# A change to a kernel

A Trainium2 kernel in raw Bass. Each change is traced through the code before it is run; then its result is given, and at the end why.

## The inputs

From the reference program:

~~~python
D_MODEL = 1024
BATCH = 1
SEQ = 512
DEPTH = 2
CHUNK = 64
N_MIXERS = 2
HEAD_SIZE = 64
N_HEADS = D_MODEL // HEAD_SIZE
D_FF = 4 * D_MODEL
CONV_WIDTH = 3
D_DECAY_LORA = 64
D_AAA_LORA = 64
D_MV_LORA = 32
D_GATE_LORA = 160
N_CONV_LAYERS = (DEPTH + 1) // 2
N_RWKV_LAYERS = DEPTH // 2
N_VRES = max(N_RWKV_LAYERS - 1, 0)
N_MOD = 6
NORM_EPS = 1e-6
GN_EPS = 64e-5
DEPTH_2 = 1
N_MEM = 256
RET_HEADS = 4
RET_DV = D_MODEL // 2 // RET_HEADS
RET_DK = RET_DV // 2
RET_QK_W = RET_HEADS * RET_DK
RET_V_W = RET_HEADS * RET_DV
DIFF_HEADS = 4
DIFF_DH = D_MODEL // 2 // DIFF_HEADS // 2
DIFF_DV = 2 * DIFF_DH
DIFF_QK_W = DIFF_HEADS * 2 * DIFF_DH
DIFF_V_W = DIFF_HEADS * DIFF_DV
MIX_W = RET_V_W + DIFF_V_W
IN_COLS = 2 * RET_QK_W + 2 * RET_V_W + 2 * DIFF_QK_W + DIFF_V_W
XATTN_HEADS = 4
XATTN_DH = D_MODEL // XATTN_HEADS
D_FF_2 = ((8 * D_MODEL // 3 + 127) // 128) * 128
RET_CHUNK = 128
Q_BLOCK = 128
ROPE_BASE = 10000.0
EPS = 1e-6
_drawn_inputs = setup_inputs
def setup_inputs(seed=0):
    out = dict(first_inputs(seed))
    for name, value in second_inputs(seed + 1).items():
        if name != "x":
            out[name + "_2"] = value
    return out
def setup_inputs(seed=0):
    import zlib
    import numpy as np
    out = dict(_drawn_inputs(seed))
    spreads = {}
    factors = {'rw_w1': 8.0,
     'rw_w2': 8.0,
     'rw_a0': 6.881,
     'rw_a1': 6.792,
     'rw_a2': 6.791,
     'rw_k_k': 2.892,
     'rw_ln_w': 6.559,
     'rw_ln_b': 8.0,
     'ffn1_norm_2': 6.202,
     'mix_norm_2': 3.218,
     'ret_out_norm_2': 8.0,
     'diff_lq1_2': 4.721,
     'diff_lk1_2': 8.0,
     'diff_out_norm_2': 25.355,
     'xattn_norm_2': 8.0,
     'mem_norm_2': 8.0,
     'ffn2_norm_2': 21.338,
     'final_norm_2': 8.016}
    for name, (base, spread) in spreads.items():
        noise = np.random.default_rng([zlib.crc32(name.encode()), seed]).standard_normal(out[name].shape)
        drawn = base * np.exp(spread * noise) if base else spread * noise
        out[name] = __import__('jax').numpy.asarray(drawn.astype(out[name].dtype))
    for name, factor in factors.items():
        out[name] = (out[name] * factor).astype(out[name].dtype)
    return out
~~~

## The kernel

This version passes the check below. Parts that the changes do not touch are left out, as marked.

~~~python
from contextlib import ExitStack
import math
from concourse import mybir
F32 = mybir.dt.float32
F32R = mybir.dt.float32r
U32 = mybir.dt.uint32
ALU = mybir.AluOpType
ACT = mybir.ActivationFunctionType
AX = mybir.AxisListType.X
MUL, ADD, SUB, MAXO = ALU.mult, ALU.add, ALU.subtract, ALU.max
VECS = ["g00", "g01", "g10", "g11", "final_g", "cw0", "cw1", "cw2",
        "mu0", "mu1", "mu2", "mu3", "mu4", "mu5", "w0", "a0", "k_k", "k_a", "r_k", "ln_w", "ln_b",
        "ffn1_norm", "mix_norm", "xattn_norm", "mem_norm", "ffn2_norm", "final_norm",
        "ret_norm", "diff_norm"]
VOFF = {n: 8 * i for i, n in enumerate(VECS)}
NRAW = 4
NSPLIT = 3
# ... lines 18 to 28 stand in the diff
KIND = {n: k for n, k, _, _ in PROJ}
BLOCKS = {n: nb for n, _, nb, _ in PROJ}
DEPTH_K = {n: kc for n, _, _, kc in PROJ}
# ... lines 32 to 40 left out
WANT = pieces()
FIRST = {}
LAST = {}
for _u, _p in enumerate(WANT):
    FIRST.setdefault(_p[0], _u)
    LAST[_p[0]] = _u
HALT = FIRST["gw2"]
WHOLE = [u for n in ("da1", "ga1", "da2", "gb1") for u in range(FIRST[n], LAST[n] + 1)]
SPLIT = [u for u in range(len(WANT)) if u not in WHOLE]
# ... lines 50 to 55 stand in the diff
        if kind == "m":
            mms = [(a, k0 + i, i) for i in range(n)]
            ended = [a] if k0 + n == DEPTH_K[name] else []
        else:
# ... lines 60 to 66 stand in the diff
        self.sems = sems
        self.value = {}
        self.counted = False
# ... lines 70 to 73 left out
    def up(self, sem, *events, by=1):
        self.count[sem] += by
        for e in events:
            self.value[e] = (self.sems[sem], self.count[sem])
        return self.sems[sem], by
    def at(self, *event):
        return self.value[event] if self.counted else (None, 0)
# ... lines 81 to 84 left out
    def wait_ge(self, sem, value):
        if self.eng is not None and self.passed.get(sem.name, 0) < value:
            self.passed[sem.name] = value
            self.eng.wait_ge(sem, value)
class Counted:
    def then_inc(self, sem, by):
        return self
# ... lines 92 to 96 left out
class Banks:
    def __init__(self):
        self.place = {}
# ... lines 100 to 102 left out
        self.before = {}
        self.held = set()
    def take(self, key, hold=False):
# ... lines 106 to 111 left out
        earlier, self.before[b], self.place[key] = self.before.get(b), key, b
        return b, earlier
    def take_two(self, key, hold=False):
# ... lines 115 to 118 left out
        earlier = [self.before[i] for i in (b, b + 1) if i in self.before]
        self.before[b] = self.before[b + 1] = key
        self.place[key] = b
# ... lines 122 to 127 stand in the diff
SC = -math.exp(-0.5)
LAMBDA_INIT = 0.8 - 0.6 * math.exp(-0.3 * 0)
MIXES = [(3, 0), (1, "d"), (4, "a"), (5, "g"), (2, 0), (0, 1)]
MIXED = [t + f for f in range(8) for t in (8, 16)] + list(range(24, 32))
# ... lines 132 to 134 left out
    at = [[] for _ in range(25)]
# ... lines 136 to 145 left out
    for hf, i in enumerate([10, 14]):
# ... lines 147 to 206 left out
    at = [[] for _ in range(30)]
# ... lines 208 to 232 left out
    at[13] = [("inverse", "ret")] + at[13] + [("spread", "ret", 0), ("spread", "ret", 1)]
    at[14] += [("spread", "ret", 2), ("spread", "ret", 3)]
    at[17] += [("root", "diff"), ("inverse", "diff")]
    at[18] = [("spread", "diff", hh) for hh in range(3)] + at[18] + [("out", 2)]
    at[19] += [("out", 3), ("out", 4), ("root", "last")]
    at[20] = [("inverse", "last")] + at[20] + [("out", 5), ("out", 6)]
# ... lines 239 to 250 left out
    at = [[] for _ in range(20)]
# ... lines 252 to 263 left out
RESIDUAL = {"cw_out": ("x0", "c", "m0"), "mw2_0a": ("c", "c2", None), "mw2_0b": ("c2", "r", "r"),
            "w_o": ("back", "m", "m1"), "mw2_1a": ("m", "m2", None), "mw2_1b": ("m2", "fg", "fg"),
            "f1d": ("f1", "at", "at"), "w_out": ("at", "xa", "xa"), "wo": ("xa", "f2", "f2"),
            "f2d": ("f2", "end", "end")}
# ... lines 268 to 270 left out
def build(nc, D, out):
    ctx = ExitStack()
    with ctx:
# ... lines 274 to 281 left out
        S = Signals({n: ctx.enter_context(nc.semaphore("s_" + n)) for n in names})
        B = Banks()
        ps = ctx.enter_context(nc.psum_tensor("ps", [128, 8, 512], F32))
        X = sb("X", [128, 8, 512])
        GH = sb("GH", [128, 2, 512])
        vec = sb("vec", [128, 8 * len(VECS)])
        ident = sb("ident", [128, 128])
        bones = sb("bones", [128, 128])
        cen = sb("cen", [128, 128])
        ones = sb("ones", [128, 128])
# ... lines 292 to 295 left out
        coef = sb("coef", [128, 8])
# ... lines 297 to 302 left out
        r4 = sb("r4", [128, 8])
# ... lines 304 to 307 left out
        RG = SQ + 8192
        WK = RG + 40960
# ... lines 310 to 312 left out
        sqt = [sqa[:, 0], sqa[:, 1]]
        acc, rstd = sqa[:, 2], sqa[:, 3]
        raw_ = at_("raw", RG, [128, NRAW, 1024])
        WHs = at_("WHs", RG + 16384, [128, NSPLIT, 1024], F32R)
        WLs = at_("WLs", RG + 16384 + 4096 * NSPLIT, [128, NSPLIT, 1024], F32R)
        HH = at_("HH", WK, [128, 8, 512], F32R)
        HL = at_("HL", WK + 16384, [128, 8, 512], F32R)
        HID = at_("HID", WK + 32768, [128, 2, 22, 512], F32R)
        tmp_ = at_("tmp", WK + 122880, [128, 4, 512])
        cbc = at_("cbc", WK + 131072, [128, 1024])[:, :]
        ada = at_("ada", WK + 98304, [128, NADA, 1024])
        ada1 = at_("ada1", WK + 32768, [128, 16, 1024])
        HM = at_("HM", WK + 32768, [128, 2, 16, 512], F32R)
        cvt = at_("cvt", WK + 49152, [128, 2 * 528 + 2 * 512])
        HP = at_("HP", WK, [128, 8 * 513])
        MX = [[at_("M%d%s" % (i, n), WK + 16416 + 32768 * i + 16384 * j, [128, 8, 512], F32R) for j, n in enumerate("HL")]
# ... lines 329 to 354 left out
        H8 = HP[:, 0:4096].rearrange("p (f t) -> p f t", t=512)
        L, R = LR[:, 0], LR[:, 1]
        K, V, A = KVA[:, 0], KVA[:, 1], KVA[:, 2]
        one = eps6[:, 0:1]
# ... lines 359 to 382 left out
        mA, mR, m1 = [over(msk[:, 64 * i:64 * i + 64], 4) for i in (0, 1, 3)]
# ... lines 384 to 396 left out
        half = lambda u: slice(64 * u, 64 * u + 64)
# ... lines 398 to 410 left out
        hm = lambda k: (HM[:, 0, k], HM[:, 1, k])
        hid = lambda k: (HID[:, 0, k], HID[:, 1, k])
        xm = lambda i: (lambda k: (MX[i][0][:, k], MX[i][1][:, k]))
        def vc(name, f, w=1):
            return vec[:, VOFF[name] + f:VOFF[name] + f + w]
        def md(layer, j, f):
            u = layer * 48 + j * 8 + f
            return mod[:, u:u + 1]
        def gate(name, m):
            g = GATE[name]
            return md(*g, m) if isinstance(g, tuple) else g
        def gains(name):
            return fg1 if GAINS[name] == "fg1" else vc(GAINS[name], 0, 8)
        def taken(*key):
            return ps[:, B.place[key]]
# ... lines 426 to 429 left out
        def pe_program(pe, on):
            def bank(*key, hold=False):
                b, earlier = B.take(key, hold)
                if earlier is not None:
                    on.wait_ge(*S.at("free", *earlier))
                return ps[:, b]
# ... lines 436 to 450 left out
            def spread(tag, col=0, part="rb"):
                o = bank(part, tag)
                on.wait_ge(*S.at("rec", tag))
                for c in range(col, col + 4):
                    w = r4[:, c:c + 1].to_broadcast([128, 128])
                    t = pe.matmul(o[:, 128 * (c - col):128 * (c - col) + 128], w, ident[:, :], start=True, stop=True)
                t.then_inc(*S.up("mm_norm", ("full", part, tag)))
            def norm(tag):
                total(tag)
                spread(tag)
                if tag in TWICE:
# ... lines 462 to 470 stand in the diff
                    for i, (m, k, c) in enumerate(mms):
                        if k == 0:
                            o[m] = bank(name, m, hold=True)[:, 0:n]
                        hi, lo = x(k)
                        w = slice(128 * c, 128 * c + 128)
                        on.wait_ge(*S.at(*high(ready(k))))
# ... lines 477 to 500 left out
                    for m in ended:
                        B.release((name, m))
                    if after:
                        after(u - FIRST[name])
            def turn(o, x, events, sem, cols=4):
# ... lines 506 to 526 stand in the diff
            norm("r")
            def raw(u):
                on.wait_ge(*S.at("raw", u))
                return raw_[:, u % NRAW]
# ... lines 531 to 574 left out
            def ready(c, f):
                on.wait_ge(*S.at("l", f))
                on.wait_ge(*S.at("a2", f))
                on.wait_ge(*S.at("K2", f))
                on.wait_ge(*S.at("R", f))
# ... lines 580 to 748 left out
            for x in SCAN:
# ... lines 750 to 765 left out
                if x[0] == "bonus" and x[2] == 1:
                    f = x[1]
                    on.wait_ge(*S.at("bn", f))
                    o = bank("bonus", f)
                    pe.matmul(o, bones[:, :], sqt[f % 2], start=True, stop=True).then_inc(*S.up("mm_scan", ("full", "bonus", f)))
                if x[0] == "group":
# ... lines 772 to 780 stand in the diff
            def norm_within(tag):
                def after(i):
# ... lines 783 to 944 left out
            def recall_in(first):
                def mid(i, place, places):
# ... lines 947 to 956 left out
        def act_program(act, on):
            weights = [0]
            warmed = [0]
            def ahead(u, limit):
                while weights[0] < min(u + AHEAD + 1, limit):
# ... lines 962 to 976 left out
                    act.activation(WHs[:, SLOT[v], 0:n], raw_[:, v % NRAW, 0:n], ACT.Copy).then_inc(*S.up("w_hi", ("hi", v)))
            def warm(func):
                i = warmed[0]
                warmed[0] += 1
                on.wait_ge(*S.at("eps"))
# ... lines 982 to 990 stand in the diff
                    for m in ended:
                        if evac:
                            evac(m)
            def root(tag):
                on.wait_ge(*S.at("full", "norm", tag))
                on.wait_ge(*S.at("eps"))
                act.activation(r4[:, 0:4], taken("norm", tag)[:, 0:4], ACT.Sqrt, scale=1.0 / 1024,
                               bias=one).then_inc(*S.up("a_norm", ("root", tag), ("free", "norm", tag)))
            def spread(tag, o=rstd):
                part = "rb2" if tag in TWICE else "rb"
                on.wait_ge(*S.at("full", part, tag))
                act.activation(o, taken(part, tag), ACT.Copy).then_inc(*S.up("a_norm", ("rstd", tag), ("free", part, tag)))
            def norm(tag):
                root(tag)
                spread(tag)
            def norm_within(tag):
                def after(i):
# ... lines 1008 to 1016 left out
            def residual(name):
                def evac(m):
                    _, to, tag = RESIDUAL[name]
                    if not tag:
                        return
                    if m == 0:
                        warm(ACT.Sqrt)
                    on.wait_ge(*S.at("X", to, m))
                    square(tag, m, X[:, m])
                    if name in GAINS:
                        act.activation(HH[:, m], X[:, m], ACT.Identity,
                                       scale=gains(name)[:, m:m + 1]).then_inc(*S.up("a_in", ("HH", tag, m)))
                    if name == "mw2_1b":
                        if m:
                            on.wait_ge(*S.at("acc2", m - 1))
                        act.activation(r1, X[:, m], ACT.Square, scale=vc("final_g", m)).then_inc(*S.up("a_norm", ("sq2", m)))
                return evac
            def shifted(tag, layer, j, f):
                on.wait_ge(*S.at("t", tag, f))
# ... lines 1036 to 1051 stand in the diff
            shifted("a", 0, 0, 0)
            spread("a")
            shifted("a", 0, 0, 1)
            ahead(-1, HALT)
            def conv(n):
                j, what = n // 3, n % 3
                if what == 0:
                    on.wait_ge(*S.at("full", "cw_in", n))
                    if j >= 2:
                        on.wait_ge(*S.at("u", j - 2))
                    act.activation(cg[j % 2], taken("cw_in", n), ACT.Copy).then_inc(*S.up("a_evac", ("cg", j), ("free", "cw_in", n)))
                if what == 2:
# ... lines 1064 to 1070 stand in the diff
                    if m >= 4:
                        on.wait_ge(*S.at("mlo", name, m - 4))
                    act.activation(tmp_[:, m % 4], taken(name, m), ACT.Relu).then_inc(*S.up("a_evac", ("relu", name, m), ("free", name, m)))
                    on.wait_ge(*S.at("relu", name, m))
# ... lines 1075 to 1091 stand in the diff
                mu, i, f = *MIXES[t // 8], t % 8
                on.wait_ge(*S.at("hs", f))
                on.wait_ge(*S.at("omu"))
                if t // 8 == 4:
                    on.wait_ge(*S.at("used", LAST["wv"]))
                dst = ML[i][:, f] if t // 8 in (0, 4) else MW[i][:, f]
                act.activation(dst, H[:, f, 1:513], ACT.Identity,
                               scale=omu[:, 8 * mu + f:8 * mu + f + 1]).then_inc(*S.up("a_mix", ("mixa", t)))
# ... lines 1100 to 1124 left out
            def copied(name, key, dst):
                def evac(m):
# ... lines 1127 to 1145 left out
            def gated(j):
                def evac(m):
# ... lines 1148 to 1225 left out
            def group_norm(c, part):
# ... lines 1227 to 1233 left out
                if part == "root":
                    on.wait_ge(*S.at("full", "gsum", c))
                    act.activation(ur[:, 16 * c:16 * c + 16], taken("gsum", c)[:, 0:16], ACT.Sqrt, scale=1.0 / 64,
                                   bias=eps6[:, 1:2]).then_inc(*S.up("a_scan", ("gr", c), ("free", "gsum", c)))
# ... lines 1238 to 1264 left out
            for m in range(8):
                if m in (2, 4):
# ... lines 1267 to 1273 stand in the diff
                    root("fg")
                    on.wait_ge(*S.at("ms2"))
                    act.activation(r4[:, 4:8], r4[:, 4:8], ACT.Sqrt, scale=1.0 / 1024, bias=one).then_inc(*S.up("a_norm", ("root2",)))
                    warm(ACT.Sigmoid)
# ... lines 1278 to 1281 left out
            def ffn(n, tag):
# ... lines 1283 to 1287 left out
                def evac(m):
# ... lines 1289 to 1302 left out
            def attend(what, *x):
# ... lines 1304 to 1338 left out
                if what == "share":
# ... lines 1340 to 1344 left out
                    act.activation(EB[n % 5][0][:, 0:w], EB[n % 5][0][:, 0:w], ACT.Copy,
                                   scale=stat[:, 4 * e0 + 3:4 * e0 + 4]).then_inc(*S.up("a_attn", ("d0", n)))
# ... lines 1347 to 1381 left out
                if what == "msum":
                    on.wait_ge(*S.at("full", "norm", "mem"))
                    act.activation(r4[:, 0:2], taken("norm", "mem")[:, 0:2], ACT.Sqrt, scale=1.0 / 1024,
                                   bias=one).then_inc(*S.up("a_norm", ("root", "mem"), ("free", "norm", "mem")))
# ... lines 1386 to 1450 left out
        def dve_program(dve, on):
            weights = [0]
            ada_next = [16]
            def ahead(u, limit):
                while weights[0] < min(u + AHEAD + 1, limit):
                    v = weights[0]
                    weights[0] += 1
                    if v in POOLED or v in WHOLE:
                        continue
                    s, n = SLOT[v], 128 * WANT[v][4]
# ... lines 1461 to 1469 stand in the diff
                    for m in ended:
                        if evac:
                            evac(m)
            def dot(u, tile):
                on.wait_ge(*S.at("ada", u))
                on.wait_ge(*S.at("cs", 1))
                dve.tensor_tensor_reduce(tile, tile, cbc, 1.0, 0.0, MUL, ADD, mod[:, u:u + 1]).then_inc(*S.up("v_mod", ("dot", u)))
                on.wait_ge(*S.at("dot", u))
            def ada_step(i=0):
# ... lines 1479 to 1486 left out
            def inverse(tag):
                on.wait_ge(*S.at("root", tag))
                dve.reciprocal(r4[:, 0:4], r4[:, 0:4]).then_inc(*S.up("v_norm", ("rec", tag)))
            def norm_within(tag):
                def after(i):
# ... lines 1492 to 1499 left out
                    dve.tensor_copy(acc[:, 0:n], sqt[0][:, 0:n]).then_inc(*S.up("v_norm", ("acc", tag, f)))
                else:
                    on.wait_ge(*S.at("acc", tag, f - 1))
                    dve.tensor_tensor(acc[:, 0:n], acc[:, 0:n], sqt[f % 2][:, 0:n], ADD).then_inc(*S.up("v_norm", ("acc", tag, f)))
            def residual(name):
                def evac(m):
                    of, to, tag = RESIDUAL[name]
# ... lines 1507 to 1524 left out
                            dve.tensor_copy(acc2, r1).then_inc(*S.up("v_norm", ("acc2", m)))
                        else:
                            on.wait_ge(*S.at("acc2", m - 1))
                            dve.tensor_tensor(acc2, acc2, r1, ADD).then_inc(*S.up("v_norm", ("acc2", m)))
# ... lines 1529 to 1533 left out
                dve.scalar_tensor_tensor(out=dst, in0=X[:, f], scalar=scalar, in1=taken("rb", tag) if at_once else rstd, op0=MUL,
                                         op1=MUL).then_inc(*S.up("v_norm", ("t", tag, f), *free))
            def shifted_by_norm(tag, f):
                if f >= 2:
                    on.wait_ge(*S.at("HL", tag, f - 2))
                scaled(tag, f, sqt[f % 2], coef[:, f:f + 1])
            def shifted(tag, layer, j, f):
                on.wait_ge(*S.at("HH", tag, f))
                dve.scalar_tensor_tensor(out=HL[:, f], in0=sqt[f % 2], scalar=md(layer, j, f), in1=HH[:, f].bitcast(F32), op0=ADD,
                                         op1=SUB).then_inc(*S.up("v_in", ("HL", tag, f)))
            def coefficients(tag, layer, j, gname):
                on.wait_ge(*S.at("mod", 6 * layer + j))
                on.wait_ge(*S.at("mod", 6 * layer + j + 1))
                dve.scalar_tensor_tensor(out=coef[:, 0:8], in0=mod[:, layer * 48 + (j + 1) * 8:layer * 48 + (j + 2) * 8], scalar=1.0,
                                         in1=vc(gname, 0, 8), op0=ADD, op1=MUL).then_inc(*S.up("v_mod", ("coef", tag)))
                on.wait_ge(*S.at("coef", tag))
# ... lines 1550 to 1552 left out
            def first_sum(f, g, done):
                on.wait_ge(*S.at("sq", "a", g))
                on.wait_ge(*done)
                dve.tensor_tensor(H8[:, f], H8[:, f], H8[:, g], ADD).then_inc(*S.up("v_norm", ("acc", "a", g)))
            def first_dot(u):
                on.wait_ge(*S.at("vec"))
                dot(u, ada1[:, u])
                if u < 8:
                    dve.tensor_tensor(mod[:, u:u + 1], mod[:, u:u + 1], adab[:, u:u + 1], ADD).then_inc(*S.up("v_mod", ("col", u)))
                else:
                    on.wait_ge(*S.at("gb"))
                    f = u - 8
                    dve.scalar_tensor_tensor(out=coef[:, f:f + 1], in0=mod[:, u:u + 1], scalar=vc("g00", f), in1=oka[:, f:f + 1], op0=MUL,
                                             op1=ADD).then_inc(*S.up("v_mod", ("coef", "a", f)))
# ... lines 1567 to 1572 stand in the diff
                shifted("a", 0, 0, f)
                if f < 7:
                    first_dot(1 + f)
# ... lines 1576 to 1587 stand in the diff
            first_dot(8)
# ... lines 1589 to 1597 stand in the diff
                if what == 0 and j == 0:
                    on.wait_ge(*S.at("full", "cw_in", 0))
                    for u in uu:
                        dve.memset(u[:, 0:2], 0.0).then_inc(*S.up("v_evac", ("upad",)))
                if what == 1:
# ... lines 1603 to 1616 left out
                    dve.scalar_tensor_tensor(out=cv[c], in0=uu[i][:, 2:514], scalar=vc("cw2", j), in1=cv[c], op0=MUL,
                                             op1=ADD).then_inc(*S.up("v_evac", ("z", j)))
                if what == 2:
                    on.wait_ge(*S.at("full", "cw_in", n))
                    on.wait_ge(*S.at("z", j))
                    dve.tensor_tensor(cv[c], cv[c], taken("cw_in", n), MUL).then_inc(*S.up("v_evac", ("zb", j), ("free", "cw_in", n)))
# ... lines 1623 to 1629 stand in the diff
                    on.wait_ge(*S.at("mhi", name, m))
                    dve.tensor_tensor(x, x, x, MUL).then_inc(*S.up("v_evac", ("t2", name, m)))
                    on.wait_ge(*S.at("t2", name, m))
                    dve.tensor_tensor(HM[:, 1, m], x, HM[:, 0, m].bitcast(F32), SUB).then_inc(*S.up("v_in", ("mlo", name, m)))
# ... lines 1634 to 1655 stand in the diff
            dve.memset(H[:, :, 0:1], 0.0).then_inc(*S.up("v_mix", ("pad",)))
            for i in range(6):
                dve.tensor_scalar(omu[:, 8 * i:8 * i + 8], vc("mu%d" % i, 0, 8), -1.0, 1.0, MUL, ADD).then_inc(*S.up("v_mix", ("omu",)))
            dve.tensor_scalar(oka[:, :], vc("k_a", 0, 8), -1.0, 1.0, MUL, ADD).then_inc(*S.up("v_mix", ("oka",)))
# ... lines 1660 to 1688 left out
            def copied(name, key, dst):
                def evac(m):
                    if m % 2 == 0:
                        on.wait_ge(*S.at("full", name, m))
                        dve.tensor_copy(dst[:, m], taken(name, m)).then_inc(*S.up("v_evac", (key, m), ("free", name, m)))
# ... lines 1694 to 1887 left out
            for n in range(9):
                if n in (3, 5):
                    ahead(FIRST["w_o"] - 2 + n // 2, len(WANT))
                if n < 8:
                    on.wait_ge(*S.at("G", n))
                    on.wait_ge(*S.at("o", 3, n // 4 * 4))
                    dve.tensor_tensor(YT[:, n], YT[:, n], K[:, n], MUL).then_inc(*S.up("v_evac", ("og", n)))
# ... lines 1895 to 1901 stand in the diff
            mlp(1)
            def norms_within(i):
                ra, rb = r4[:, 0:4], r4[:, 4:8]
                if i == 0:
                    inverse("fg")
                    on.wait_ge(*S.at("rec", "fg"))
                    dve.tensor_tensor(rb, ra, ra, MUL).then_inc(*S.up("v_norm", ("rr",)))
                    on.wait_ge(*S.at("rr"))
                    on.wait_ge(*S.at("full", "norm", "fg2"))
                    dve.tensor_tensor(rb, rb, taken("norm", "fg2")[:, 0:4], MUL).then_inc(*S.up("v_norm", ("ms2",), ("free", "norm", "fg2")))
# ... lines 1912 to 1914 left out
                    dve.tensor_tensor(rb, rb, ra, MUL).then_inc(*S.up("v_norm", ("rec", "fg2")))
# ... lines 1916 to 1920 left out
            def ffn(n, tag):
# ... lines 1922 to 1927 left out
                    dve.tensor_tensor(pr[i], pr[i], pr[i - 1], MUL).then_inc(*S.up("v_evac", ("h3", n, j)))
                    on.wait_ge(*S.at("hhi", n, j))
                    dve.tensor_tensor(HID[:, 1, j], pr[i], HID[:, 0, j].bitcast(F32), SUB).then_inc(*S.up("v_in", ("hlo", n, j)))
                def evac(m):
# ... lines 1932 to 1938 left out
                    dve.tensor_tensor(pr[2 * (j % 4) + e], taken(name, m), rstd, MUL).then_inc(*S.up("v_evac", ("pr", n, j, e), ("free", name, m)))
# ... lines 1940 to 2048 left out
                    dve.tensor_tensor(MNs[:, 1, f], MEM[:, f], MNs[:, 0, f].bitcast(F32), SUB).then_inc(*S.up("v_in", ("mnlo", f)))
# ... lines 2050 to 2068 left out
                    dve.tensor_tensor(HL[:, f], sqt[f % 2], HH[:, f].bitcast(F32), SUB).then_inc(*S.up("v_in", ("HL", "xa", f)))
# ... lines 2070 to 2152 left out
        def sp_program(sp, on):
            def weights(first, last):
                for v in range(first, last):
                    name, kind, a, k, n = WANT[v]
                    if KIND[name] in "efg":
                        name, a = (name + "_m", a - WIDE[KIND[name]]) if kind == "m" else (name + "_k", a)
                    src = D[name][a, k] if kind != "m" else D[name][a, :, 128 * k:128 * (k + n)]
                    if v >= NRAW and not HALT <= v < HALT + NRAW:
                        on.wait_ge(*S.at("used" if v - NRAW in WHOLE else "lo", v - NRAW))
                    sp.dma_start(raw_[:, v % NRAW, 0:128 * n], src).then_inc(*S.up("w_raw%d" % (v % NRAW), ("raw", v), by=16))
# ... lines 2163 to 2177 stand in the diff
            weights(HALT, HALT + NRAW)
            on.wait_ge(*S.at("Y", 3, 1))
            sp.dma_start(X[:, :, :], D["x_keep"]).then_inc(*S.up("x_in", ("X", "back", 7), by=16))
            a, m = FIRST["w_in"] + AHEAD + NRAW, FIRST["w_out"] + AHEAD + NRAW
# ... lines 2182 to 2207 left out
def kernel(**inp):
# ... lines 2209 to 2305 left out
    arrays, D = {}, {}
# ... lines 2307 to 2309 left out
        D[n] = nc.dram_tensor("in_" + n, v.shape, mb.dt.from_np(v.dtype), kind="ExternalInput").ap()
    D["x_keep"] = nc.dram_tensor("x_keep", (128, 8, 512), mb.dt.float32, kind="Internal").ap()
# ... lines 2312 to 2316 left out
~~~

## The check

Each version is built for the chip and then run in the instruction-level simulator with its race detector on. The run must end, and the outputs must be finite and agree with the reference within bounds. A version can fail by a data race, a semaphore race, a deadlock, NaN or inf, wrong values, a read of memory that it has not written, or a refusal by the build. The simulator fills memory that was never written with NaN and refuses most reads of bytes that still belong to an earlier tile.

## Change 1, to the kernel above

~~~diff
--- before.py
+++ after.py
@@ -18,11 +18,11 @@
 NADA = 6
 AHEAD = 2
 PROJ = [("cw_in", "e", 24, 8), ("cw_out", "m", 8, 8),
-        ("mw1_0a", "e", 16, 8), ("mw2_0a", "m", 8, 16), ("mw1_0b", "m", 16, 8), ("mw2_0b", "m", 8, 16),
+        ("mw1_0a", "f", 16, 8), ("mw2_0a", "m", 8, 16), ("mw1_0b", "m", 16, 8), ("mw2_0b", "m", 8, 16),
         ("wv", "g", 8, 8), ("da1", "m", 1, 8), ("ga1", "m", 1, 8), ("da2", "k", 8, 1), ("gb1", "m", 1, 8),
         ("wk", "g", 8, 8), ("wr", "g", 8, 8),
         ("gw2", "k", 8, 2), ("w_o", "g", 8, 8),
-        ("mw1_1a", "e", 16, 8), ("mw2_1a", "m", 8, 16), ("mw1_1b", "m", 16, 8), ("mw2_1b", "m", 8, 16),
+        ("mw1_1a", "f", 16, 8), ("mw2_1a", "m", 8, 16), ("mw1_1b", "m", 16, 8), ("mw2_1b", "m", 8, 16),
         ("f1gu", "f", 44, 8), ("f1d", "m", 8, 22),
         ("w_in", "f", 24, 8), ("w_out", "g", 8, 8), ("wkv", "m", 16, 8), ("wq", "m", 8, 8), ("wo", "g", 8, 8),
         ("f2gu", "f", 44, 8), ("f2d", "m", 8, 22)]
@@ -50,6 +50,7 @@
 SLOT = {u: (i - SPLIT.index(HALT)) % NSPLIT for i, u in enumerate(SPLIT)}
 EARLIER = {u: SPLIT[i - NSPLIT] for i, u in enumerate(SPLIT) if i >= NSPLIT and not HALT <= u < HALT + NSPLIT}
 POOLED = range(FIRST["w_in"] + 8, LAST["w_in"] + 1)
+TOKENS = [slice(0, 256), slice(256, 512)]
 def steps(name):
     for u in range(FIRST[name], LAST[name] + 1):
         _, kind, a, k0, n = WANT[u]
@@ -60,7 +61,7 @@
             mms = [(a * n + i, k0, i) for i in range(n)]
             ended = [m for m, _, _ in mms] if k0 == DEPTH_K[name] - 1 else []
         yield u, mms, ended
-TWICE = ("a", "m0", "r", "m1")
+TWICE = ("a", "r")
 HIGH = {"HL": "HH", "zlo": "zhi", "mlo": "mhi", "xlo": "xhi", "oglo": "oghi", "hlo": "hhi", "olo": "ohi", "mnlo": "mnhi", "oxlo": "oxhi"}
 class Signals:
     def __init__(self, sems):
@@ -122,6 +123,8 @@
         if hold:
             self.held |= {b, b + 1}
         return b, earlier
+    def forget(self, key):
+        self.before.pop(self.place[(key,)])
     def release(self, key, n=1):
         for i in range(n):
             self.held.discard(self.place[key] + i)
@@ -462,9 +465,72 @@
                     spread(tag, 0, "rb2")
             def high(key):
                 return (HIGH[key[0]], *key[1:])
-            def dense(name, x, ready, n=512, after=None, mid=None):
-                o = {}
-                for u, mms, ended in steps(name):
+            def total_half(tag, hf):
+                o = bank("norm", tag, hf)
+                cs = (2 * hf, 2 * hf + 1)
+                on.wait_ge(*S.at("acc", tag, 6, hf))
+                for c in cs:
+                    pe.matmul(o[:, c:c + 1], acc[:, 128 * c:128 * c + 128], ones[:, 0:1], start=c == cs[0], stop=False)
+                on.wait_ge(*S.at("sq", tag, 7, hf))
+                for c in cs:
+                    t = pe.matmul(o[:, c:c + 1], sqt[1][:, 128 * c:128 * c + 128], ones[:, 0:1], start=False, stop=c == cs[1])
+                t.then_inc(*S.up("mm_norm", ("full", "norm", tag, hf)))
+            def spread_half(tag, hf):
+                o = bank("rb", tag, hf)
+                on.wait_ge(*S.at("rec", tag, hf))
+                for i in range(2):
+                    w = r4[:, 2 * hf + i:2 * hf + i + 1].to_broadcast([128, 128])
+                    t = pe.matmul(o[:, 128 * i:128 * i + 128], w, ident[:, :], start=True, stop=True)
+                t.then_inc(*S.up("mm_norm", ("full", "rb", tag, hf)))
+            def halves(name, x, ready, tag, then):
+                last, first, o = list(steps(name))[-2:], list(steps(then))[:3], {}
+                def ending(u, mms, hf, mid=None):
+                    for i, (m, k, c) in enumerate(mms):
+                        if mid and i == mid[0]:
+                            mid[1](tag, 0)
+                        hi, lo = (v[:, TOKENS[hf]] for v in x(k))
+                        d, w, s = o[m][:, TOKENS[hf]], slice(128 * c, 128 * c + 128), SLOT[u]
+                        on.wait_ge(*S.at("hi", u))
+                        on.wait_ge(*S.at(*ready(k)))
+                        pe.matmul(d, WHs[:, s, w], hi, start=i == 0, stop=False)
+                        pe.matmul(d, WHs[:, s, w], lo, start=False, stop=False)
+                        on.wait_ge(*S.at("lo", u))
+                        t = pe.matmul(d, WLs[:, s, w], hi, start=False, stop=i == 7)
+                    t.then_inc(*S.up("mm_dense", ("full", name, m, hf), *([("used", u)] if hf else [])))
+                def beginning(u, mms, hf):
+                    s, ts = SLOT[u], TOKENS[hf]
+                    on.wait_ge(*S.at("hi", u))
+                    for m, k, c in mms:
+                        if k == 0 and hf == 0:
+                            o[m] = bank(then, m, hold=True)
+                        on.wait_ge(*S.at("HH", tag, k, hf))
+                        pe.matmul(o[m][:, ts], WHs[:, s, 128 * c:128 * c + 128], HH[:, k, ts], start=k == 0 and hf == 0, stop=False)
+                    on.wait_ge(*S.at("lo", u))
+                    for m, k, c in mms:
+                        pe.matmul(o[m][:, ts], WLs[:, s, 128 * c:128 * c + 128], HH[:, k, ts], start=False, stop=False)
+                    on.wait_ge(*S.at("HL", tag, k, hf))
+                    for m, k, c in mms:
+                        t = pe.matmul(o[m][:, ts], WHs[:, s, 128 * c:128 * c + 128], HL[:, k, ts], start=False, stop=False)
+                    if hf:
+                        t.then_inc(*S.up("mm_dense", ("used", u)))
+                for u, mms, _ in last:
+                    o[mms[0][0]] = bank(name, mms[0][0], hold=True)
+                    ending(u, mms, 0)
+                ending(*last[0][:2], 1, (4, total_half))
+                ending(*last[1][:2], 1, (0, spread_half))
+                beginning(*first[0][:2], 0)
+                for _, mms, _ in last:
+                    B.release((name, mms[0][0]))
+                total_half(tag, 1)
+                beginning(*first[1][:2], 0)
+                spread_half(tag, 1)
+                beginning(*first[2][:2], 0)
+                for u, mms, _ in first:
+                    beginning(u, mms, 1)
+                return o
+            def dense(name, x, ready, n=512, after=None, mid=None, part=slice(None), o=None):
+                o = o or {}
+                for u, mms, ended in list(steps(name))[part]:
                     s = SLOT[u]
                     apart = WANT[u][1] == "k" and not ended
                     on.wait_ge(*S.at("hi", u))
@@ -506,21 +572,24 @@
                 for j in range(cols):
                     t = pe.transpose(o[:, 128 * j:128 * j + 128], x(j), ident[:, :])
                 t.then_inc(*S.up(sem, *events))
-            o = bank("norm", "a")
+            o, idle = bank("norm", "a"), bank("idle")
             on.wait_ge(*S.at("ones"))
-            for f, done in ((0, ("acc", "a", 3)), (4, ("acc", "a", 6)), (7, ("sq", "a", 7))):
+            for f, done, n in ((0, ("acc", "a", 3), 18), (4, ("acc", "a", 7), 8)):
+                for _ in range(n):
+                    pe.matmul(idle[:, 0:128], ones[:, :], ones[:, :], start=True, stop=True)
                 on.wait_ge(*S.at(*done))
                 for c in range(4):
-                    t = pe.matmul(o[:, c:c + 1], H8[:, f, 128 * c:128 * c + 128], ones[:, 0:1], start=f == 0 and c == 0, stop=f == 7 and c == 3)
+                    t = pe.matmul(o[:, c:c + 1], H8[:, f, 128 * c:128 * c + 128], ones[:, 0:1], start=f == 0 and c == 0, stop=f == 4 and c == 3)
             t.then_inc(*S.up("mm_norm", ("full", "norm", "a")))
             on.wait_ge(*S.at("tables"))
             spread("a")
             spread("a", 0, "rb2")
+            B.forget("idle")
             dense("cw_in", h, lambda k: ("HL", "a", k))
-            dense("cw_out", hm, lambda k: ("zlo", k))
+            dense("cw_out", hm, lambda k: ("zlo", k), part=slice(0, -2))
+            o = halves("cw_out", hm, lambda k: ("zlo", k), "m0", "mw1_0a")
             for layer in (0,):
-                norm("m0")
-                dense("mw1_0a", h, lambda k: ("HL", "m0", k))
+                dense("mw1_0a", h, lambda k: ("HL", "m0", k), part=slice(3, None), o=o)
                 dense("mw2_0a", hm, lambda k: ("mlo", "mw1_0a", k))
                 dense("mw1_0b", h, lambda k: ("HL", "m0", k))
                 dense("mw2_0b", hm, lambda k: ("mlo", "mw1_0b", k))
@@ -772,9 +841,9 @@
                     group(*x[1:])
                 if x[0] == "through":
                     through(*x[1:])
-            dense("w_o", xm(0), lambda k: ("oglo", k))
-            norm("m1")
-            dense("mw1_1a", h, lambda k: ("HL", "m1", k))
+            dense("w_o", xm(0), lambda k: ("oglo", k), part=slice(0, -2))
+            o = halves("w_o", xm(0), lambda k: ("oglo", k), "m1", "mw1_1a")
+            dense("mw1_1a", h, lambda k: ("HL", "m1", k), part=slice(3, None), o=o)
             dense("mw2_1a", hm, lambda k: ("mlo", "mw1_1a", k))
             dense("mw1_1b", h, lambda k: ("HL", "m1", k))
             dense("mw2_1b", hm, lambda k: ("mlo", "mw1_1b", k))
@@ -982,9 +1051,9 @@
                 if i:
                     on.wait_ge(*S.at("warm", i - 1))
                 act.activation(st[:, 7:8], eps6[:, 0:1], func).then_inc(*S.up("a_warm", ("warm", i)))
-            def dense(name, evac=None, after=None):
+            def dense(name, evac=None, after=None, part=slice(None)):
                 limit = HALT if FIRST[name] < HALT else len(WANT)
-                for u, _, ended in steps(name):
+                for u, _, ended in list(steps(name))[part]:
                     ahead(u, limit)
                     if after:
                         after(u - FIRST[name])
@@ -1036,16 +1105,55 @@
                 if tag == "a":
                     on.wait_ge(*S.at("col", f))
                 act.activation(HH[:, f], sqt[f % 2], ACT.Identity, bias=md(layer, j, f)).then_inc(*S.up("a_in", ("HH", tag, f)))
+            def halves(name, layer):
+                to, tag = RESIDUAL[name][1:]
+                p, limit = FIRST["mw1_%da" % layer], HALT if layer == 0 else len(WANT)
+                def squared(f, hf):
+                    on.wait_ge(*S.at("acc", tag, f - 2))
+                    on.wait_ge(*S.at("X", to, f, hf))
+                    act.activation(sqt[f % 2][:, TOKENS[hf]], X[:, f, TOKENS[hf]], ACT.Square).then_inc(*S.up("a_norm", ("sq", tag, f, hf)))
+                def rooted(hf):
+                    cs = slice(2 * hf, 2 * hf + 2)
+                    on.wait_ge(*S.at("full", "norm", tag, hf))
+                    act.activation(r4[:, cs], taken("norm", tag, hf)[:, cs], ACT.Sqrt, scale=1.0 / 1024,
+                                   bias=one).then_inc(*S.up("a_norm", ("root", tag, hf), ("free", "norm", tag, hf)))
+                def shifted_half(f, hf):
+                    on.wait_ge(*S.at("t", tag, f, hf))
+                    act.activation(HH[:, f, TOKENS[hf]], sqt[f % 2][:, TOKENS[hf]], ACT.Identity,
+                                   bias=md(layer, 3, f)).then_inc(*S.up("a_in", ("HH", tag, f, hf), ("HH", tag, f)))
+                def factors(hf):
+                    on.wait_ge(*S.at("t", tag, 0, hf))
+                    act.activation(rstd[:, TOKENS[hf]], taken("rb", tag, hf)[:, 0:256],
+                                   ACT.Copy).then_inc(*S.up("a_norm", ("rstd", tag, hf), ("rstd", tag), ("free", "rb", tag, hf)))
+                ahead(p - 2, limit)
+                squared(6, 0)
+                squared(7, 0)
+                rooted(0)
+                squared(6, 1)
+                shifted_half(0, 0)
+                factors(0)
+                ahead(p - 1, limit)
+                shifted_half(1, 0)
+                squared(7, 1)
+                ahead(p, limit)
+                shifted_half(2, 0)
+                rooted(1)
+                shifted_half(0, 1)
+                factors(1)
+                shifted_half(1, 1)
+                shifted_half(2, 1)
+                ahead(p + 1, limit)
+                for f in (3, 4):
+                    shifted(tag, layer, 3, f)
             def first_square(f):
                 on.wait_ge(*S.at("X", "x0", f // 2 * 2 + 1))
                 act.activation(H8[:, f], X[:, f], ACT.Square).then_inc(*S.up("a_norm", ("sq", "a", f)))
-            for f in range(4):
+            warm(ACT.Sigmoid)
+            for f in range(8):
                 first_square(f)
             on.wait_ge(*S.at("cb"))
             act.activation(sqt[0], cbc[:, 0:512], ACT.Sigmoid).then_inc(*S.up("a_norm", ("csig", 0)))
             act.activation(sqt[1], cbc[:, 512:1024], ACT.Sigmoid).then_inc(*S.up("a_norm", ("csig", 1)))
-            for f in range(4, 8):
-                first_square(f)
             warm(ACT.Sqrt)
             root("a")
             ahead(-2, HALT)
@@ -1064,7 +1172,7 @@
                     on.wait_ge(*S.at("zb", j))
                     act.activation(HM[:, 0, j], cv[j % 4], ACT.Copy).then_inc(*S.up("a_evac", ("zhi", j)))
             dense("cw_in", conv, lambda i: shifted("a", 0, 0, i + 2) if i < 6 else None)
-            dense("cw_out", residual("cw_out"))
+            dense("cw_out", residual("cw_out"), part=slice(0, -2))
             def hidden(name):
                 def evac(m):
                     on.wait_ge(*S.at("full", name, m))
@@ -1075,17 +1183,13 @@
                     act.activation(HM[:, 0, m], tmp_[:, m % 4], ACT.Square).then_inc(*S.up("a_evac", ("mhi", name, m)))
                 return evac
             def mlp(layer):
-                warm(ACT.Sqrt)
-                root("m%d" % layer)
-                shifted("m%d" % layer, layer, 3, 0)
-                spread("m%d" % layer)
-                for f in range(1, 3):
-                    shifted("m%d" % layer, layer, 3, f)
+                halves(("cw_out", "w_o")[layer], layer)
                 def within(i):
-                    if i < 5:
-                        shifted("m%d" % layer, layer, 3, i + 3)
+                    if i < 6:
+                        shifted("m%d" % layer, layer, 3, i + 2)
                 for half in "ab":
-                    dense("mw1_%d%s" % (layer, half), hidden("mw1_%d%s" % (layer, half)), within if half == "a" else None)
+                    dense("mw1_%d%s" % (layer, half), hidden("mw1_%d%s" % (layer, half)), within if half == "a" else None,
+                          slice(3, None) if half == "a" else slice(None))
                     dense("mw2_%d%s" % (layer, half), residual("mw2_%d%s" % (layer, half)))
             mlp(0)
             def mix_first(t):
@@ -1267,7 +1371,7 @@
                     ahead(FIRST["w_o"] - 2 + m // 2, len(WANT))
                 on.wait_ge(*S.at("og", m))
                 act.activation(MX[0][0][:, m], YT[:, m], ACT.Copy).then_inc(*S.up("a_in", ("oghi", m)))
-            dense("w_o", residual("w_o"))
+            dense("w_o", residual("w_o"), part=slice(0, -2))
             mlp(1)
             def norms_within(i):
                 if i == 0:
@@ -1461,9 +1565,9 @@
                     on.wait_ge(*S.at("hi", v))
                     dve.tensor_tensor(WLs[:, s, 0:n], raw_[:, v % NRAW, 0:n], WHs[:, s, 0:n].bitcast(F32),
                                       SUB).then_inc(*S.up("w_lo", ("lo", v)))
-            def dense(name, evac=None, after=None):
+            def dense(name, evac=None, after=None, part=slice(None)):
                 limit = HALT if FIRST[name] < HALT else len(WANT)
-                for u, _, ended in steps(name):
+                for u, _, ended in list(steps(name))[part]:
                     ahead(u, limit)
                     if after:
                         after(u - FIRST[name])
@@ -1567,6 +1671,8 @@
             def first(f):
                 on.wait_ge(*S.at("coef", "a", f))
                 shifted_by_norm("a", f)
+                if f < 2:
+                    ahead(f - 2, HALT)
                 if f < 7:
                     first_dot(9 + f)
                 on.wait_ge(*S.at("col", f))
@@ -1576,12 +1682,13 @@
             first_sum(0, 1, S.at("sq", "a", 0))
             first_sum(0, 2, S.at("acc", "a", 1))
             first_sum(0, 3, S.at("acc", "a", 2))
+            first_sum(4, 5, S.at("sq", "a", 4))
+            first_sum(4, 6, S.at("acc", "a", 5))
+            first_sum(4, 7, S.at("acc", "a", 6))
             for i in range(2):
                 on.wait_ge(*S.at("csig", i))
                 dve.tensor_tensor(cbc[:, 512 * i:512 * i + 512], cbc[:, 512 * i:512 * i + 512], sqt[i],
                                   MUL).then_inc(*S.up("v_mod", ("cs", i)))
-            first_sum(4, 5, S.at("sq", "a", 4))
-            first_sum(4, 6, S.at("acc", "a", 5))
             on.wait_ge(*S.at("vec"))
             dve.scalar_tensor_tensor(out=oka[:, :], in0=adab[:, 8:16], scalar=1.0, in1=vc("g00", 0, 8), op0=ADD,
                                      op1=MUL).then_inc(*S.up("v_mod", ("gb",)))
@@ -1589,9 +1696,7 @@
             inverse("a")
             first_dot(0)
             first(0)
-            ahead(-2, HALT)
             first(1)
-            ahead(-1, HALT)
             def conv(n):
                 j, what = n // 3, n % 3
                 c, i = j % 4, j % 2
@@ -1623,7 +1728,62 @@
                     on.wait_ge(*S.at("zhi", j))
                     dve.tensor_tensor(HM[:, 1, j], cv[c], HM[:, 0, j].bitcast(F32), SUB).then_inc(*S.up("v_in", ("zlo", j)))
             dense("cw_in", conv, lambda i: first(i + 2) if i < 6 else ada_step())
-            dense("cw_out", residual("cw_out"), ada_step)
+            dense("cw_out", residual("cw_out"), ada_step, slice(0, -2))
+            def halves(name, layer):
+                of, to, tag = RESIDUAL[name]
+                p, limit = FIRST["mw1_%da" % layer], HALT if layer == 0 else len(WANT)
+                def evict(m, hf):
+                    on.wait_ge(*S.at("full", name, m, hf))
+                    x = X[:, m, TOKENS[hf]]
+                    done = [("X", to, m, hf)] + ([("X", to, m), ("free", name, m)] if hf else [])
+                    dve.scalar_tensor_tensor(out=x, in0=taken(name, m)[:, TOKENS[hf]], scalar=gate(name, m), in1=x, op0=MUL,
+                                             op1=ADD).then_inc(*S.up("v_evac", *done))
+                def add_half(hf):
+                    on.wait_ge(*S.at("sq", tag, 6, hf))
+                    on.wait_ge(*S.at("acc", tag, 5))
+                    a = acc[:, TOKENS[hf]]
+                    dve.tensor_tensor(a, a, sqt[0][:, TOKENS[hf]], ADD).then_inc(*S.up("v_norm", ("acc", tag, 6, hf)))
+                def inverse_half(hf):
+                    on.wait_ge(*S.at("root", tag, hf))
+                    r = r4[:, 2 * hf:2 * hf + 2]
+                    dve.reciprocal(r, r).then_inc(*S.up("v_norm", ("rec", tag, hf)))
+                def scaled_half(f, hf):
+                    on.wait_ge(*(S.at("rstd", tag, hf) if f else S.at("full", "rb", tag, hf)))
+                    if f == 2:
+                        on.wait_ge(*S.at("HL", tag, 0, hf))
+                    r = rstd[:, TOKENS[hf]] if f else taken("rb", tag, hf)[:, 0:256]
+                    dve.scalar_tensor_tensor(out=sqt[f % 2][:, TOKENS[hf]], in0=X[:, f, TOKENS[hf]], scalar=coef[:, f:f + 1], in1=r, op0=MUL,
+                                             op1=MUL).then_inc(*S.up("v_norm", ("t", tag, f, hf)))
+                def low(f, hf):
+                    on.wait_ge(*S.at("HH", tag, f, hf))
+                    dve.scalar_tensor_tensor(out=HL[:, f, TOKENS[hf]], in0=sqt[f % 2][:, TOKENS[hf]], scalar=md(layer, 3, f),
+                                             in1=HH[:, f, TOKENS[hf]].bitcast(F32), op0=ADD,
+                                             op1=SUB).then_inc(*S.up("v_in", ("HL", tag, f, hf), ("HL", tag, f)))
+                ahead(p - 2, limit)
+                evict(6, 0)
+                add_half(0)
+                evict(7, 0)
+                coefficients(tag, layer, 3, "g%d1" % layer)
+                inverse_half(0)
+                evict(6, 1)
+                add_half(1)
+                scaled_half(0, 0)
+                low(0, 0)
+                scaled_half(1, 0)
+                ahead(p - 1, limit)
+                evict(7, 1)
+                low(1, 0)
+                scaled_half(2, 0)
+                ahead(p, limit)
+                low(2, 0)
+                inverse_half(1)
+                for f in range(3):
+                    scaled_half(f, 1)
+                    low(f, 1)
+                ahead(p + 1, limit)
+                shifted_by_norm(tag, 3)
+                shifted_by_norm(tag, 4)
+                shifted(tag, layer, 3, 3)
             def hidden(name):
                 def evac(m):
                     x = tmp_[:, m % 4]
@@ -1634,22 +1794,17 @@
                 return evac
             def mlp(layer, after=None):
                 tag = "m%d" % layer
-                inverse(tag)
-                coefficients(tag, layer, 3, "g%d1" % layer)
-                shifted_by_norm(tag, 0)
-                shifted(tag, layer, 3, 0)
-                shifted_by_norm(tag, 1)
-                shifted_by_norm(tag, 2)
-                shifted(tag, layer, 3, 1)
+                halves(("cw_out", "w_o")[layer], layer)
                 def within(i):
-                    if i < 5:
-                        shifted_by_norm(tag, i + 3)
                     if i < 6:
-                        shifted(tag, layer, 3, i + 2)
+                        shifted_by_norm(tag, i + 2)
+                    if i < 7:
+                        shifted(tag, layer, 3, i + 1)
                     elif after:
                         after(i)
                 for half in "ab":
-                    dense("mw1_%d%s" % (layer, half), hidden("mw1_%d%s" % (layer, half)), within if half == "a" else after)
+                    dense("mw1_%d%s" % (layer, half), hidden("mw1_%d%s" % (layer, half)), within if half == "a" else after,
+                          slice(3, None) if half == "a" else slice(None))
                     dense("mw2_%d%s" % (layer, half), residual("mw2_%d%s" % (layer, half)), after)
             mlp(0, ada_step)
             on.wait_ge(*S.at("full", "norm", "r"))
@@ -1895,7 +2050,7 @@
                 if n:
                     on.wait_ge(*S.at("oghi", n - 1))
                     dve.tensor_tensor(MX[0][1][:, n - 1], YT[:, n - 1], MX[0][0][:, n - 1].bitcast(F32), SUB).then_inc(*S.up("v_in", ("oglo", n - 1)))
-            dense("w_o", residual("w_o"))
+            dense("w_o", residual("w_o"), None, slice(0, -2))
             on.wait_ge(*S.at("vec"))
             dve.tensor_tensor(fg1, vc("final_g", 0, 8), vc("ffn1_norm", 0, 8), MUL).then_inc(*S.up("v_norm", ("fg1",)))
             on.wait_ge(*S.at("fg1"))
@@ -2163,15 +2318,14 @@
             for i in range(4):
                 b = slice(2 * i, 2 * i + 2)
                 sp.dma_start(X[:, b, :], D["xT"][:, b, :]).then_inc(*S.up("x_first%d" % i, ("X", "x0", 2 * i + 1), by=16))
-                if i == 1:
-                    sp.dma_start(cbc, D["cb"]).then_inc(*S.up("c_in", ("cb",), by=16))
+            sp.dma_start(cbc, D["cb"]).then_inc(*S.up("c_in", ("cb",), by=16))
             sp.dma_start(adab[:, :], D["adab"]).then_inc(*S.up("const_in", by=16))
             sp.dma_start(vec[:, :], D["vec"]).then_inc(*S.up("const_in", ("vec",), by=16))
             for f in range(8):
                 for u in (8 + f, f):
                     sp.dma_start(ada1[:, u], D["adaw"][u]).then_inc(*S.up("ada_first%d" % u, ("ada", u), by=16))
-                if 1 <= f <= NRAW:
-                    weights(f - 1, f)
+                if f < NRAW:
+                    weights(f, f + 1)
             weights(NRAW, HALT)
             for hf in range(2):
                 on.wait_ge(*S.at("T", 3, hf, 4))
~~~

### Trace

1. Hunks in order, no judgement.
- `PROJ`: `mw1_0a`, `mw1_1a` go from kind "e" to "f" (piece shapes, host layout).
- `TOKENS` splits 512 columns into 0:256 and 256:512. `TWICE` drops m0 and m1. `Banks.forget` is new.
- PE: `total_half`, `spread_half`, `halves`; `dense` gains `part` and `o`.
- PE prologue: an idle bank with 18 and 8 filler matmuls; the "a" total is now two groups instead of three.
- PE `cw_out` and `w_o`: the last two pieces and the first three of `mw1_*a` run in `halves`.
- ACT: `halves`, eight first squares before the sigmoids, `within` shifted.
- DVE: `ahead` moved into `first`; sums reordered; `halves`; `within` shifted.
- SP: `cb` loaded after all of X; weights 0..3 one trip earlier.

2. Prologue sums. `first_sum(4, 7, ...)` puts square 7 into `H8[:, 4]` under ("acc","a",7), and PE waits for that event before reading f = 4. The start flag is on f = 0, c = 0 only; columns 1..3 find cleared bits and overwrite, then f = 4 adds. Complete.

3. Idle bank. `idle` is written only by PE, after the "ones" wait, and never read. `B.forget("idle")` drops its predecessor, so the next taker has no "free" wait; both writers are PE, and the Trainium skill states that matmuls complete in program order. Nothing is lost.

4. Can `ahead(f - 2, HALT)` inside `first` block DVE? For f = 0 it needs hi(0), which ACT makes before its `shifted("a", 0, 0, 0)`. For f = 1 it needs hi(1), which ACT makes after `shifted("a", 0, 0, 1)`; that needs t(a,1), just issued, and col 1, from `first_dot(1)` in `first(0)`. The wait is met.

5. Three split slots serve p-2, p-1, p. Piece p+1 takes p-2's slot after `("used", u)`, given only at hf = 1; p+2 takes p-1's; p+3 takes p's after `beginning(u, mms, 1)`. ACT and DVE reach `ahead(p - 1)` after X(6,1), `ahead(p)` after X(7,1), and `ahead(p + 1)` after the hf = 1 HH/HL work. No slot is overwritten early.

6. Deadlock search on the chain. PE: (6,0), (7,0), (6,1) with total 0 at i = 4, then spread 0, (7,1), beginning p, total 1, beginning p+1, spread 1. Total 0 needs acc(6,0) and sq(7,0), which follow evictions of half 0 only. Spread 0 needs rec(0), after root(0). Evict (7,1) needs ending (7,1), which needs only spread 0. Total 1 needs acc(6,1) and sq(7,1). Rec(1) needs low(2,0), whose HH(2,0) ACT gives before `rooted(1)`. No cycle appears in the printed lines.

7. SBUF overlap in `w_o`. MX[0][0] starts at WK+16416, HL at WK+16384. `low(0, 0)` writes bytes 16384..17408, touching only k = 0, tokens below 256, whose reads ended with (7,0); X(7,0) orders that through the norm chain. `low(1, 0)` writes 18432..19456 and meets the last 32 bytes of k = 0, half 1 (17440..18464), which ending (7,1) reads. DVE runs `evict(7, 1)` before it, and that waits for full(7,1). Ordered.

8. The `sqt` tiles. `scaled_half(1, 0)` overwrites sqt[1] half 0, which `total_half(tag, 0)` reads; it waits rstd(0), which follows t(0,0), which follows spread 0 on PE after that total. For hf = 1 the same chain runs through rb 1. ACT and DVE also read the rb bank one after the other, since `factors` waits t(0,hf).

9. Later trips. `part=slice(3, None)` makes `within` start at i = 3: DVE scales 5 and finishes 4; ACT shifts 5; at i = 5 both reach 7 and 6; at i = 6 DVE finishes 7. HL 3 is made inside `halves`. All eight indices occur once. Two fewer `ada_step` calls precede `coefficients`; the body of `ada_step` and the widths of "e" and "f" are left out, as are the lines making ("acc", tag, 5).

10. PSUM banks of the two last blocks. `o[mms[0][0]] = bank(name, mms[0][0], hold=True)` gives block 6 one bank, both halves in it: 512 fp32 are 2 KiB, columns 0..255 and 256..511. After ending (6,0), `("full", name, m, hf)` lets DVE run `evict(6, 0)`, which reads `taken(name, m)[:, TOKENS[hf]]`. PE then issues (7,0) in another bank and `ending(*last[0][:2], 1, (4, total_half))`, which writes block 6's bank again. Is that write ordered after the DVE read?

11. In that call i = 0..3 meet only `S.at("hi", u)`, `S.at(*ready(k))` and `S.at("lo", u)`. All three were already passed at hf = 0, and none comes from the eviction. The first wait that depends on `evict(6, 0)` is acc(6,0) inside `mid[1](tag, 0)`, at i == 4. So twelve matmuls (four k, three each) write the bank unordered with the read. The event ("X", to, 6, 0) is never waited on by PE here; the "free" event comes only with hf = 1.

12. Do disjoint columns excuse it? The Trainium skill's PSUM page says a TensorE write and a VectorE read in one bank and quadrant collide even at disjoint columns, and that the guard must be by bank. Both accesses cover all 128 partitions. Timing gives (7,0)'s 24 matmuls of slack, but DVE first runs `ahead(p - 2, limit)`, which waits on hi(p), so the eviction can start late. Nothing orders the pair.

13. Block 7 for comparison. `ending(*last[1][:2], 1, (0, spread_half))` waits rec(0) before its first matmul; rec(0) follows root(0), total 0, sq(7,0), X(7,0). Its bank is ordered. The `beginning` banks have no reader until both halves finish.

14. Weighing. Slots, SBUF overlaps and the wait chain show no fault on the printed lines. The open place is block 6's bank: matmuls i = 0..3 of half 1 against `evict(6, 0)`, in both `cw_out` and `w_o`, met first in `cw_out`. The forecast is a PSUM bank conflict reported as a data race. The doubt is whether the detector reports unordered accesses to one bank at disjoint columns when their times happen not to overlap.

Verdict before the run: it fails with a data race (chance of passing: 37 in 100).

### Result

The version failed with a data race.

~~~text
PsumBankConflict: PSUM bank conflict (core 0): PE WRITE(ps) and the earlier DVE READ(ps) both use PSUM bank 2, partitions 0-31, and nothing orders them: the earlier instruction is DVE instruction #224 and engine PE is only synchronized with DVE instructions through #217.
Prior Instruction I-19027 : DVE TensorScalarPtr wait:S[s_mm_dense]>=38 out=[dt.float32@X_set+3072:[[4096, 128], [1, 256]]] in=[dt.float32@ps_set+1024:[[4096, 128], [1, 256]], dt.float32@mod_set+22:[[96, 128], [1, 1]], dt.float32@X_set+3072:[[4096, 128], [1, 256]]] op0=AluOpType.mult reverse0=False op1=AluOpType.add reverse1=False apply_transpose=False is_tensor_scalar_addr=False is_scalar_tensor_tensor=True is_tensor_tensor_scan=False negate_second_output=False  update:S[s_v_evac]++1
Current Instruction I-1029 :  PE Matmult out=[dt.float32@ps_set+1280:[[4096, 128], [1, 256]]] in=[dt.float32r@HM_60_set+256:[[16384, 128], [1, 256]], dt.float32r@WHs_51_set+1024:[[3072, 128], [1, 128]]] start_tensor_calc=True stop_tensor_calc=False tile_size=(128, 128) tile_position=(0, 0) 
~~~

## Trying a fix

Steps 10 to 12 found this. The DVE read at `ps_set+1024` with `X_set+3072` is `evict(6, 0)`; the PE write at `ps_set+1280` opens `ending` for block 6, half 1. PE knows DVE only through #217, not #224. It needs the half 0 eviction event before that write.

~~~diff
--- before.py
+++ after.py
@@ -486,4 +486,6 @@
                 last, first, o = list(steps(name))[-2:], list(steps(then))[:3], {}
                 def ending(u, mms, hf, mid=None):
+                    if hf:
+                        on.wait_ge(*S.at("X", RESIDUAL[name][1], mms[0][0], 0))
                     for i, (m, k, c) in enumerate(mms):
                         if mid and i == mid[0]:
~~~

PE now waits for ("X", to, m, 0) before half 1 touches the bank, in `cw_out` and `w_o`. The new wait closes no cycle: `evict(6, 0)` needs only full(6,0) and piece p's split, and `evict(7, 0)` adds only sq(6,0). For block 7 it merely precedes the wait on rec(0). No count or space changes. The risk left is a second fault in left-out lines or in the later half-block work that this one hid. Chance of passing: 77 in 100.

The patched version passed the check.

The run confirms that the printed wait clears the conflict in `cw_out` and that `w_o` passes with it; the patched version was not run on a chip. It cures the fault and gives up the overlap of `evict(6, 0)` with block 6's first twelve half 1 matmuls. For block 7 the wait is already implied by rec(0). The forecast's "adds only sq(6,0)" is false: `evict(7, 0)` also waits for full(7,0), and `add_half(0)` for acc 5.

## Why change 1 failed

The rule is by bank: a TensorE write and a VectorE read in one bank and quadrant collide even at disjoint columns, as the Trainium skill's PSUM page says. A chip would be harmed whenever the two overlap in time. In the passing kernel a block's bank was written whole before DVE read it, and its next user waited on "free".

The trace in hindsight. Steps 10 to 12 decided it, and they hold.

Step 9 has a false phrase: "at i = 5 both reach 7 and 6". DVE scales 7 and finishes 6 there, but ACT's `shifted(..., i + 2)` reaches 7 only; its 6 falls at i = 4. The conclusion that every index occurs once holds. Its last clause is also inexact: the lines that raise `("acc", tag, f)` are printed, and the call that reaches them with f = 5 is left out.

The result settles part of step 14's doubt: this checker reports an unordered pair at disjoint columns, with "nothing orders them" as its ground; the message does not say whether the two overlapped in time. The failing run stopped in `cw_out`, so it did not show the same fault in `w_o`; the patched version has the wait there too, as PE's `halves` is shared.

To carry over. When a change splits a matmul output by columns so that one half is evicted while the other is still to be accumulated, check whether both halves share a PSUM bank, and if so find the wait, direct or through a chain as for block 7, that puts the eviction before the second half's first matmul.
